# Transformer layer: adaptive norm, two attention kinds, 32-expert MoE, final norm

A Trainium2 kernel in Tile, and a series of changes to it. Each change is traced through the code, then its result is given.

The kernel normalises and modulates the input, projects it with operands split into a high and a low float32r part, and runs 128 attention steps over eight head pairs, softmax with bias for the first four and a sigmoid scan for the rest. While a pair is being attended, `Units` feeds the next pair's projections and the later stages into the steps at a paced rate. Output projection, routing and 32 experts of up to `cap` rows follow, with a conditional overflow pass and a final normalisation. Most large SBUF tiles share the 49 slots of tag "u"; in PSUM, `wide` tiles use tag "S" and single banks tag "b". Tile generates every semaphore, and a tile keeps its slot until its last accessor is done.

## The inputs

The reference program's inputs, by name, type and shape:

~~~text
x: float32 [1, 1024, 1024]
c: float32 [1, 1024]
w_ada: float32 [1, 1024, 6144]
b_ada: float32 [1, 6144]
g_mix: float32 [1, 1024]
w_in: float32 [1, 1024, 3072]
g_dil_out: float32 [1, 512]
g_sb_out: float32 [1, 512]
w_out: float32 [1, 1024, 1024]
g_ffn: float32 [1, 1024]
w_group: float32 [1, 1024, 4]
w_expert: float32 [1, 1024, 32]
w_gate: float32 [1, 32, 1024, 512]
w_up: float32 [1, 32, 1024, 512]
w_down: float32 [1, 32, 512, 1024]
g_final: float32 [1024]
~~~

## The kernel

This version passes the check below. Parts that the changes do not touch are left out, as marked.

~~~python
import numpy as np
import concourse.bass as bass
import concourse.bacc as bacc
import concourse.tile as tile
from concourse import mybir
from concourse.bass_utils import run_bass_kernel_spmd
F32 = mybir.dt.float32
F32R = mybir.dt.float32r
BF16 = mybir.dt.bfloat16
I32 = mybir.dt.int32
U32 = mybir.dt.uint32
AF = mybir.ActivationFunctionType
ALU = mybir.AluOpType
AX = mybir.AxisListType
PSUM = bass.MemoryType.PSUM
DRAM = bass.MemoryType.DRAM
T = 1024
D = 1024
KT = 8
NE = 32
CAP = 96
EPS = 1e-6
NSLOT = 49
ROW = 1028
BIG = 1.0e30
L7 = 3
OSP = 24
LDS = [10, 11, 12, 13, 14, 15, 18, 24, 30, 36, 36]
PACE = 3
VADD = 2
XA, TA, DA = 6, 4, 5
LLX = 36
SLX = 4
LT = 24
PLO = ()
class Units:
    def __init__(self, items=()):
        self.items = [i if isinstance(i, tuple) else (i, 1, None) for i in items]
        self.total = sum(i[1] for i in self.items)
        self.spent = 0
    def upto(self, frac):
        while self.items and self.spent + self.items[0][1] / 2 <= frac * self.total:
            fn, cost, ready = self.items[0]
            if ready is not None and not ready():
                return
            self.items.pop(0)
            self.spent += cost
            fn()
    def take(self, n):
        for _ in range(n):
            fn, cost, _ = self.items.pop(0)
            self.spent += cost
            fn()
    def rest(self):
        self.take(len(self.items))
def build(nc, tc, I, out, cap=CAP):
    from contextlib import ExitStack
    ctx = ExitStack()
    pool = lambda name, bufs, **kw: ctx.enter_context(tc.tile_pool(name=name, bufs=bufs, **kw))
# ... lines 60 to 65 left out
    V, A, G, PE = nc.vector, nc.scalar, nc.gpsimd, nc.tensor
    GATE = [0]
    def load(dst, src):
        d = nc.sync.dma_start(dst, src)
        if not GATE[0]:
            return
        queue_after(d, act_now())
    def act_now():
        return next(i for i in reversed(nc.cur_bb.bb.instructions) if i.engine == mybir.EngineType.Activation)
    def queue_after(d, ins):
        tc.add_manual_dep(d.ins, ins.name, mybir.DependencyInfo(
            mybir.DependencyClass.Sync, mybir.DependencyReason.DATA), reason="order of transfers")
    def slot(name, dt=F32):
        return up.tile([128, ROW], dt, name=name, tag="u")[:, :1024]
    def bank(name, shape=(128, 512)):
        return pB.tile(list(shape), F32, name=name, tag="b")
    def wide(name):
        return pS.tile([128, 1024], F32, name=name, tag="S")
    def f32(ap):
        return ap.bitcast(F32)
    ident = cp.tile([128, 128], F32, name="ident")
    identb = cp.tile([128, 128], BF16, name="identb")
    negb = cp.tile([128, 128], BF16, name="negb")
    trib = cp.tile([128, 128], BF16, name="trib")
    onesb = cp.tile([128, 128], BF16, name="onesb")
    ones = cp.tile([128, 128], F32, name="ones")
    iot = cp.tile([128, NE], F32, name="iot")
    tid = cp.tile([128, KT], I32, name="tid")
    cols = cp.tile([128, 80], F32, name="cols")
    wr = cp.tile([128, KT, 36], F32, name="wr")
    eps = cp.tile([128, 1], F32, name="eps")
    nc.sync.dma_start(cols, I["cols"])
    nc.sync.dma_start(ident, I["ident"])
    G.memset(eps, EPS)
    G.memset(ones, 1.0)
    G.memset(onesb, 1.0)
    modc = cp.tile([128, 48], F32, name="modc")
    amix = cp.tile([128, KT], F32, name="amix")
    affn = cp.tile([128, KT], F32, name="affn")
# ... lines 105 to 107 left out
    def rsqrt(dst, ss, n, scale):
        t = sp.tile([128, 4, n], F32, name="rs", tag="rs%d" % n)
        v, h, u, q = (t[:, i] for i in range(4))
        V.tensor_scalar(v, ss, scale, EPS, op0=ALU.mult, op1=ALU.add)
        V.tensor_scalar(q.bitcast(I32), v.bitcast(I32), -0.5, 1597463007.0, op0=ALU.mult, op1=ALU.add)
        V.tensor_scalar(h, v, -0.5, None, op0=ALU.mult)
        for i in range(3):
            if n == 1:
                V.scalar_tensor_tensor(u, q, h, q, op0=ALU.mult, op1=ALU.mult)
            else:
                V.tensor_mul(u, q, q)
                V.tensor_mul(u, u, h)
            V.scalar_tensor_tensor(dst if i == 2 else q, u, 1.5, q, op0=ALU.add, op1=ALU.mult)
# ... lines 121 to 131 left out
    def ada(v, k):
        w = slot(f"wada{v}_{k}")
        r = v * 1024 + k * 128
        load(w, I["w_adaT"][r:r + 128, :])
        return w
    def ada_red(w, v, k):
        V.tensor_tensor_reduce(w, w, sc, op0=ALU.mult, op1=ALU.add, scale=1.0, scalar=0.0,
                               accum_out=modc[:, v * 8 + k:v * 8 + k + 1])
    def load_wqk(i):
        raw = slot(f"wqk{i}")
        load(raw, I["wqk"][i])
        return raw
    def load_wv(m, s):
        raw = slot(f"wv{m}_{s}")
        load(raw, I["wv"][m, :, s * 1024:(s + 1) * 1024])
        return raw
    wa, wraw = {}, {}
    for k in range(KT):
        wa[k] = (ada(1, k), ada(0, k))
        if k == 0:
            wraw[0], wraw[1], wraw[2] = load_wqk(0), load_wqk(1), load_wv(0, 0)
        elif k == 2:
            wraw[3] = load_wv(0, 1)
    sq = [slot("xsq0")] + [slot(f"xsq{k}") for k in range(1, KT)]
    for k in range(KT):
        A.activation(sq[k], xT[k], AF.Square)
        if k:
            V.tensor_add(sq[0], sq[0], sq[k])
# ... lines 160 to 162 left out
    def mod_k(k):
        ada_red(wa[k][0], 1, k)
        ada_red(wa[k][1], 0, k)
        V.tensor_add(mod3[:, 0:2, k], mod3[:, 0:2, k], bad3[:, 0:2, k])
        V.scalar_tensor_tensor(amix[:, k:k + 1], modc[:, 8 + k:9 + k], 1.0, g_mix[:, k:k + 1],
                               op0=ALU.add, op1=ALU.mult)
    mod_k(0)
    rx = cp.tile([128, KT], F32, name="rx")
    rsqrt(rx, ssx, KT, 1.0 / D)
    Rps = wide("Rps")
    dgs = slot("dgs")
# ... lines 174 to 178 left out
    for i in range(4):
        hi, lo = slot(f"w0_{i}h", F32R), slot(f"w0_{i}l", F32R)
        if i == 3:
            Rb = slot("Rb")
            A.activation(Rb, Rps, AF.Copy)
        A.activation(hi, wraw[i], AF.Copy)
        (G if i > 1 else V).tensor_sub(lo, wraw[i], f32(hi))
        wsp[i] = [w.rearrange("p (k c) -> p k c", k=KT if i < 2 else 4) for w in (hi, lo)]
# ... lines 187 to 189 left out
    acc = dp.tile([T, D], F32, name="acc")
    rows = dp.tile([4, 1024], F32, name="rows")
    def ada_units():
        us = []
        st = {}
        def fetch(v, k):
            st[v, k] = ada(v, k)
        def red(v, k):
            ada_red(st[v, k], v, k)
        order = [(v, k) for v in (2, 4, 3, 5) for k in range(KT)]
        for i, (v, k) in enumerate(order):
            us.append(lambda v=v, k=k: (fetch(v, k), red(v, k)))
        def fin():
            V.tensor_add(modc[:, 16:48], modc[:, 16:48], b_ada[:, 16:48])
            V.scalar_tensor_tensor(affn, modc[:, 32:40], 1.0, g_ffn, op0=ALU.add, op1=ALU.mult)
            for i, src in enumerate((modc[:, 16:24], affn, modc[:, 24:32], modc[:, 40:48])):
                nc.sync.dma_start(rows[i].rearrange("(k p) -> p k", p=128), src)
        us.append(fin)
        return us
    def split(raw, name, hi=A, lo=V):
        h = slot(name + "h", F32R)
        l = slot(name + "l", F32R)
        (A.copy if hi is A else hi.tensor_copy)(h, raw)
        lo.tensor_sub(l, raw, f32(h))
        return h, l
    QK = {}
    def qk_alloc(p, which):
        if which == 0:
            QK[p] = dict(sa=slot(f"sa{p}", F32R), sb=slot(f"sb{p}", F32R))
        else:
            QK[p].update(ka=slot(f"ka{p}", F32R), kb=slot(f"kb{p}", F32R), kl=slot(f"kl{p}", F32R))
    def qk_evac(p, which, c, ps):
        t = QK[p]
        if which == 0:
            A.activation(t["sa"][0:64, c], ps[0:64], AF.Copy)
            A.activation(t["sb"][64:128, c], ps[64:128], AF.Copy)
            V.tensor_sub(t["sa"][64:128, c], ps[0:64], f32(t["sa"][0:64, c]))
            V.tensor_sub(t["sb"][0:64, c], ps[64:128], f32(t["sb"][64:128, c]))
        else:
            A.activation(t["ka"][0:64, c], ps[0:64], AF.Copy)
            A.activation(t["kb"][64:128, c], ps[64:128], AF.Copy)
            V.tensor_sub(t["kl"][0:64, c], ps[0:64], f32(t["ka"][0:64, c]))
            V.tensor_sub(t["kl"][64:128, c], ps[64:128], f32(t["kb"][64:128, c]))
            A.activation(t["ka"][64:128, c], ps[0:64], AF.Copy)
            A.activation(t["kb"][0:64, c], ps[64:128], AF.Copy)
    def qk_units(p):
        st = {}
        def fetch(which):
            st["raw", which] = load_wqk(2 * p + which)
        def prep(which):
            hi, lo = split(st.pop(("raw", which)), f"w{which}{p}")
            st[which] = (hi.rearrange("p (k c) -> p k c", k=KT), lo.rearrange("p (k c) -> p k c", k=KT))
        def mm(which, half, k0):
            if k0 == 0:
                if half == 0:
                    qk_alloc(p, which)
                st["ps"] = bank(f"pj{p}_{which}_{half}")
            ps = st["ps"]
            hi, lo = st[which]
            c = slice(half * 512, half * 512 + 512)
            for k in (k0, k0 + 1):
                PE.matmul(ps, hi[:, k, :], hh[k][:, c], start=(k == 0), stop=False)
                PE.matmul(ps, hi[:, k, :], hl[k][:, c], start=False, stop=False)
                PE.matmul(ps, lo[:, k, :], hh[k][:, c], start=False, stop=(k == KT - 1))
            if k0 == 6:
                qk_evac(p, which, c, ps)
        out = []
        for which in (0, 1):
            ms = [(lambda w=which, h=h, k=k0: mm(w, h, k)) for h in (0, 1) for k0 in (0, 2, 4, 6)]
            out.append((lambda w=which: fetch(w), lambda w=which: prep(w), ms))
        return out
    VV = {}
    def v_units(m):
        st = {}
        def fetch():
            for s in (0, 1):
                st["raw", s] = load_wv(m, s)
        def prep():
            for s in (0, 1):
                hi, lo = split(st.pop(("raw", s)), f"wv{m}_{s}", hi=V)
                st["h", s] = hi.rearrange("p (k c) -> p k c", k=4)
                st["l", s] = lo.rearrange("p (k c) -> p k c", k=4)
        def mm(tt, k0):
            if k0 == 0:
                if tt == 0:
                    VV[m] = [slot(f"v{m}_{s}").rearrange("p (t c) -> p t c", t=4) for s in (0, 1)]
                st["ps"] = bank(f"pv{m}_{tt}", (128, 256))
            ps = st["ps"]
            c = slice(tt * 128, tt * 128 + 128)
            for k in range(k0, k0 + 4):
                wh, wl = st["h", k // 4][:, k % 4], st["l", k // 4][:, k % 4]
                PE.matmul(ps, hh[k][:, c], wh, start=(k == 0), stop=False)
                PE.matmul(ps, hh[k][:, c], wl, start=False, stop=False)
                PE.matmul(ps, hl[k][:, c], wh, start=False, stop=(k == KT - 1))
            if k0 == 4:
                A.activation(VV[m][tt // 4][:, tt % 4], ps, AF.Copy)
        return [(fetch, prep, [(lambda t=tt, k=k0: mm(t, k)) for tt in range(KT) for k0 in (0, 4)])]
    oT_dram = dp.tile([4, 128, 4, 256], F32, name="oT_dram")
    osum = {}
    OT, OG, r_out, Bt = {}, {}, {}, {}
    ready = set()
    S, P, PT = {}, {}, {}
    def info(s):
        p, i = divmod(s, 16)
        if p == KT - 1:
            return p, 2 * (3 - i // 4) + i % 4 // 2, i % 2, False
        return p, i // 2, i % 2, p < 4
    def load_bias(p):
        for hd in (0, 1):
            Bt[p, hd] = slot(f"B{p}_{hd}")
            load(Bt[p, hd], I["bias"][2 * p + hd])
    def qk(s_):
        p, qb, hd, dil = info(s_)
        t = QK[p]
        L = T - 128 * qb
        s = wide(f"S{s_}")
        S[s_] = s
        q = slice(qb * 128, qb * 128 + 128)
        sq, kk = (t["sa"], t["ka"]) if hd == 0 else (t["sb"], t["kb"])
        r = slice(0, 64) if hd == 0 else slice(64, 128)
        for c0 in range(0, L, 512):
            n = min(512, L - c0)
            kc = slice(qb * 128 + c0, qb * 128 + c0 + n)
            o = s[:, c0:c0 + n]
            last = dil or c0 > 0
            PE.matmul(o, sq[:, q], kk[:, kc], start=True, stop=False)
            PE.matmul(o, sq[r, q], t["kl"][r, kc], start=False, stop=last)
            if not last:
                PE.matmul(s[:, 0:128], identb, negb, start=False, stop=True)
    def soft_a(s_):
        p, qb, hd, dil = info(s_)
        L = T - 128 * qb
        s = S.pop(s_)[:, :L]
        e = slot(f"P{s_}")
        P[s_] = [e]
        if dil:
            e = e[:, :L]
            st = sp.tile([128, 4], F32, name=f"st{s_}", tag="st", bufs=4)
            V.tensor_tensor_reduce(e, s, Bt[p, hd][:, :L], op0=ALU.add, op1=ALU.min, scale=-0.125,
                                   scalar=BIG, accum_out=st[:, 0:1])
            A.activation(e, e, AF.Exp, bias=st[:, 0:1], scale=-1.0, accum_out=st[:, 2:3])
            P[s_].append(st)
        else:
            k = slot(f"K{s_}")
            A.activation(k[:, :L], s, AF.Sigmoid, scale=-0.125)
            A.activation(e[:, :L], s, AF.Sigmoid, scale=0.125)
            P[s_].append(k)
    def soft_b(s_):
        p, qb, hd, dil = info(s_)
        L = T - 128 * qb
        b, k = P[s_]
        if dil:
            V.reciprocal(k[:, 3:4], k[:, 2:3])
            V.tensor_scalar_mul(b[:, :L], b[:, :L], k[:, 3:4])
        else:
            V.tensor_tensor_scan(k[:, :L], k[:, :L], k[:, :L], 1.0, op0=ALU.mult, op1=ALU.bypass)
            V.tensor_mul(b[:, 1:L], b[:, 1:L], k[:, 0:L - 1])
    def trans(s_):
        p, qb, hd, dil = info(s_)
        g, qo = qb // 2, qb % 2
        nj = KT - 2 * g
        if qo == 0:
            PT[p, g, hd] = [slot(f"PT{s_}_{x}").rearrange("p (j q) -> p j q", j=4)
                            for x in range((nj + 3) // 4)]
        e = P.pop(s_)[0]
        for x in range((nj + 3) // 4):
            j0, j1 = max(4 * x, qo), min(4 * x + 4, nj)
            if j1 <= j0:
                continue
            tp = bank(f"tp{s_}_{x}").rearrange("p (j q) -> p j q", j=4)
            for jl in range(j0, j1):
                PE.transpose(tp[:, jl - 4 * x, :], e[:, (jl - qo) * 128:(jl - qo) * 128 + 128], ident)
            dst = PT[p, g, hd][x][:, j0 - 4 * x:j1 - 4 * x, qo * 128:qo * 128 + 128]
            if dil or (s_ + x) % 4 == 0:
                A.activation(dst, tp[:, j0 - 4 * x:j1 - 4 * x, :], AF.Copy)
            else:
                V.tensor_copy(dst, tp[:, j0 - 4 * x:j1 - 4 * x, :])
    def pv(p, g):
        nj = KT - 2 * g
        ps = bank(f"o{p}_{g}", (128, 256))
        if p >= 4:
            if p == 4:
                OG[g] = slot(f"og{g}").rearrange("p (i q) -> p i q", i=4)
            dst = OG[g][:, p - 4]
        else:
            if g == 0:
                OT[p] = slot(f"oT{p}").rearrange("p (g q) -> p g q", g=4)
            dst = OT[p][:, g]
        order = list(range(1, nj)) + [0]
        pt = [PT.pop((p, g, hd)) for hd in (0, 1)]
        for n, jl in enumerate(order):
            j = 2 * g + jl
            w = 256 if jl else 128
            for hd in (0, 1):
                c = (p % 2) * 128 + hd * 64
                PE.matmul(ps[hd * 64:hd * 64 + 64, 0:w], VV[p // 2][j // 4][:, j % 4, c:c + 64],
                          pt[hd][jl // 4][:, jl % 4, 0:w],
                          start=(n == 0), stop=(n == nj - 1))
        A.activation(dst, ps, AF.Copy)
        squares(p, g, dst)
        if p == 7:
            split_o(1, g, OG.pop(g), slice(3, 4))()
        elif p < 4 and g == 3:
            nc.sync.dma_start(oT_dram.rearrange("g r i q -> r i g q")[:, p], OT.pop(p))
    def squares(p, g, src):
        grp = p // 4
        if p % 4 == 0 and grp not in osum:
            osum[grp] = slot(f"osum{grp}").rearrange("p (g q) -> p g q", g=4)
        if p % 4 == 0:
            G.tensor_mul(osum[grp][:, g], src, src)
        else:
            sq = sp.tile([128, 256], F32, name=f"osq{p}_{g}", tag="osq", bufs=1)
            G.tensor_mul(sq, src, src)
            G.tensor_add(osum[grp][:, g], osum[grp][:, g], sq)
    for grp in (0, 1):
        r_out[grp] = cp.tile([128, KT], F32, name=f"r_out{grp}")
    def norm_tiles(grp, t0, t1):
        ss = bank(f"sso{grp}_{t0}", (128, KT))
        for tt in range(t0, t1):
            PE.matmul(ss[:, tt:tt + 1], osum[grp][:, tt // 2, tt % 2 * 128:tt % 2 * 128 + 128], ones[:, 0:1],
                      start=True, stop=True)
        rsqrt(r_out[grp][:, t0:t1], ss[:, t0:t1], t1 - t0, 1.0 / 512)
    bc = {}
    WO, OS, X1 = {}, {}, {}
    def load_bc(i, name):
        bc[name] = slot("bc_" + name)
        load(bc[name], rows[i:i + 1, :].broadcast_to([128, 1024]))
    def load_wo(k):
        WO[k] = slot(f"wo{k}")
        load(WO[k], I["w_out"][k * 128:(k + 1) * 128, :])
    def gate_wo(k, eng):
        eng.tensor_mul(WO[k], WO[k], bc["gate"])
    def split_wo(k):
        raw = WO[k]
        hi, lo = WO[k] = (slot(f"wo{k}h", F32R), slot(f"wo{k}l", F32R))
        A.activation(hi, raw, AF.Copy, scale=g_out[:, k:k + 1])
        return lambda: V.scalar_tensor_tensor(lo, raw, g_out[:, k:k + 1], f32(hi), op0=ALU.mult, op1=ALU.subtract)
    OS = {}
    def load_o(g):
        OT["d", g] = slot(f"oTr{g}").rearrange("p (i q) -> p i q", i=4)
        load(OT["d", g], oT_dram[g])
    def split_o(grp, g, raw, part=slice(0, 4)):
        if (grp, g) not in OS:
            OS[grp, g] = tuple(slot(f"o{grp}{g}{n}", F32R).rearrange("p (i q) -> p i q", i=4) for n in "hl")
        hi, lo = OS[grp, g]
        A.activation(hi[:, part], raw[:, part], AF.Copy)
        return lambda: V.tensor_sub(lo[:, part], raw[:, part], f32(hi[:, part]))
    def load_x1(tt, src):
        X1[tt] = slot(f"x1_{tt}")
        load(X1[tt], src[tt * 128:tt * 128 + 128, :])
# ... lines 440 to 453 left out
    def x1_store(tt):
        nc.sync.dma_start(acc[tt * 128:tt * 128 + 128, :], X1.pop(tt))
    TL = [6, 7, 4, 5, 2, 3, 0, 1]
    def out_units():
        us = []
        put = lambda f, cost=0: us.append((f, cost, None))
        low = {}
        def start():
            GATE[0] = 1
            load_bc(0, "gate")
            for k in range(4):
                load_wo(k)
            load_o(3)
            load_o(2)
            for tt in TL[:2]:
                load_x1(tt, I["x"])
        def wsplit(k):
            low["w", k] = split_wo(k)
        def osplit(g):
            low["o", g] = split_o(0, g, OT.pop(("d", g)))
        put(start)
        put(lambda: None, 2)
        put(lambda: gate_wo(0, V))
        put(lambda: gate_wo(1, G))
        put(lambda: osplit(3))
        put(lambda: (wsplit(0), gate_wo(2, V)), 1)
        put(lambda: (low.pop(("o", 3))(), low.pop(("w", 0))(), wsplit(1), gate_wo(3, G)), 1)
        put(lambda: (low.pop(("w", 1))(), wsplit(2)), 1)
        put(lambda: (low.pop(("w", 2))(), wsplit(3)), 1)
        put(lambda: low.pop(("w", 3))())
        for n, tt in enumerate(TL):
            k, g = 4 + n // 2, tt // 2
            put(lambda t=tt: out_mm(0, t, 0), 2)
            if n + 2 < KT:
                put(lambda t=TL[n + 2]: load_x1(t, I["x"]))
            if n % 2 == 0:
                put(lambda k=k: load_wo(k))
                if g > 0:
                    put(lambda g=g: osplit(g - 1))
            else:
                put(lambda k=k: gate_wo(k, G))
                if g > 1:
                    put(lambda g=g: load_o(g - 2))
            put(lambda t=tt: out_mm(0, t, 1), 2)
            if n % 2 == 0:
                if g > 0:
                    put(lambda g=g: low.pop(("o", g - 1))())
                if k > 4:
                    put(lambda k=k: low.pop(("w", k - 1))())
            else:
                put(lambda k=k: wsplit(k))
            put(lambda t=tt: x1_store(t))
        put(lambda: low.pop(("w", 7))())
        return us
    h2d = dp.tile([T, ROW], F32, name="h2d")
    lst = dp.tile([cap * NE, 1], I32, name="lst")
    ini = cp.tile([cap, NE], I32, name="ini")
    G.memset(ini, 4095)
    nc.sync.dma_start(lst.rearrange("(s e) c -> s (e c)", e=NE), ini)
    csum = cp.tile([128, NE], BF16, name="csum")
    G.memset(csum, 0.0)
    wov = cp.tile([128, NE, KT], F32, name="wov")
    lg8s = [cp.tile([128, 8], F32, name=f"lg8_{i}") for i in (0, 1)]
    for t8 in lg8s:
        G.memset(t8, -BIG)
    R = {}
    scat = []
    def small(tt, shape, name, dt=F32):
        return sp.tile([128] + list(shape), dt, name=f"{name}{tt}", tag=name)
# ... lines 523 to 532 left out
    def logits(tt):
        h2T = R[tt]
        lt = bank(f"lt{tt}", (36, 128))
        for k in range(KT):
            PE.matmul(lt, wr[:, k, :], h2T[:, k * 128:(k + 1) * 128], start=(k == 0), stop=(k == KT - 1))
        lts = h2T[:36, 0:128]
        A.activation(lts, lt, AF.Copy)
        R[tt] = lts
# ... lines 541 to 614 left out
    def norm2(tt):
# ... lines 616 to 619 left out
        ss2 = sp.tile([128, 2], F32, name=f"ss2_{tt}", tag="ss2")
        r2 = sp.tile([128, 1], F32, name=f"r2_{tt}", tag="r2")
# ... lines 622 to 624 left out
        H2[tt] = (x1, h2, ss2, r2)
    def norm2b(tt, late):
        c = slice(tt * 128, tt * 128 + 128)
        x1, h2, ss2, r2 = H2[tt]
# ... lines 629 to 636 left out
    EW, ES, XE, ST = {}, {}, {}, {}
# ... lines 638 to 663 left out
    def split_to(n):
        while splitted[0] < min(n, len(wseq)):
            o = wseq[splitted[0]]
            ES[o] = split(EW.pop(o), "es%s%d_%d" % o, lo=G if splitted[0] % 12 in PLO else V)
            splitted[0] += 1
    PRE = [0]
    def end_units():
        p0 = lambda f: (f, 0, None)
        us = [p0(lambda: (load_bc(1, "a"), load_bc(2, "sh"), load_x1(TL[0], acc), load_x1(TL[1], acc)))]
        for n in range(KT + 3):
            rdy = (lambda g=TL[n] // 2: g in ready) if n < KT else None
            if n < KT:
                us.append((lambda t=TL[n]: out_mm(1, t, 0), 2, rdy))
                if n + 2 < KT:
                    us.append(p0(lambda t=TL[n + 2]: load_x1(t, acc)))
            if 1 <= n <= KT:
                us.append(p0(lambda t=TL[n - 1], n=n: norm2b(t, n >= KT - 1)))
            if 2 <= n < KT + 2:
                us.append((lambda t=TL[n - 2]: logits(t), 1, None))
            if n < KT:
                us.append((lambda t=TL[n]: (out_mm(1, t, 1), norm2(t)), 2, None))
            if 2 <= n < KT + 2:
                us.append(p0(lambda t=TL[n - 2]: route1(t)))
            if 1 <= n <= KT:
                us.append((lambda t=TL[n - 1]: route0(t), 0.5, None))
            if n >= 3:
                us.append(p0(lambda t=TL[n - 3]: route2(t)))
                us.append(p0(lambda t=TL[n - 3]: route3(t)))
            us.append(p0(lambda n=n: load_to(LOADS[n])))
        return us
    LOADS = LDS
    jobs = {0: qk_units(1), 1: qk_units(2) + v_units(1), 2: qk_units(3), 3: qk_units(4) + v_units(2),
            4: qk_units(5), 5: qk_units(6) + v_units(3), 6: qk_units(7), 7: []}
    flat = [(p, j) for p in range(KT) for j in jobs[p]]
    work = {p: [] for p in range(KT)}
    seq = []
    for n, (p, (fetch, prep, ms)) in enumerate(flat):
        seq.append((p, fetch, prep, ms))
    for n, (p, fetch, prep, ms) in enumerate(seq):
        items = list(ms)
        h = len(items) // 2
        if n + 1 < len(seq):
            items.insert(h, seq[n + 1][2])
        if n + 2 < len(seq):
            items.insert(1, seq[n + 2][1])
        work[p] += items
    for k in range(KT):
        a = slot(f"hh{k}", F32R)
        b = slot(f"hl{k}", F32R)
        (V if k == 0 else G).tensor_mul(xT[k], xT[k], Rb)
        V.tensor_scalar(xT[k], xT[k], amix[:, k:k + 1], modc[:, k:k + 1], op0=ALU.mult, op1=ALU.add)
        A.activation(a, xT[k], AF.Copy)
        if k + 1 < KT:
            mod_k(k + 1)
# ... lines 718 to 722 left out
        if k == 6:
            seq[0][2]()
        hh.append(a)
        hl.append(b)
        for i in (0, 1):
            hi, lo = wsp[i]
            for half in (0, 1):
                c = slice(half * 512, half * 512 + 512)
                ps = pw[i][:, c]
                PE.matmul(ps, hi[:, k, :], a[:, c], start=(k == 0), stop=False)
                PE.matmul(ps, lo[:, k, :], a[:, c], start=False, stop=False)
                PE.matmul(ps, hi[:, k, :], b[:, c], start=False, stop=(k == KT - 1))
        wh, wl = (w[:, k % 4] for w in wsp[2 + k // 4])
        for tt in range(KT):
            c = slice(tt * 128, tt * 128 + 128)
            ps = pb[tt // 2][:, (tt % 2) * 256:(tt % 2) * 256 + 256]
            PE.matmul(ps, a[:, c], wh, start=(k == 0 and tt % 2 == 0), stop=False)
            PE.matmul(ps, a[:, c], wl, start=False, stop=False)
            PE.matmul(ps, b[:, c], wh, start=False, stop=(k == KT - 1 and tt % 2 == 1))
    au = ada_units()
    for i, u in enumerate(au):
        work[i // 11].insert(3 * (i % 11) + 2, u)
    ou = out_units()
    OSPLIT = OSP
    work[6] += ou[:OSPLIT]
    work[7] = ou[OSPLIT:] + end_units()
    nc.sync.dma_start(wr, I["wr"])
    cst = slot("cst")
    nc.sync.dma_start(cst[:, 0:256], I["masks"])
    V.tensor_copy(negb, cst[:, 0:128])
    V.tensor_copy(trib, cst[:, 128:256])
# ... lines 754 to 757 left out
    for i in range(4):
        (V.tensor_copy if i % 2 else A.copy)(VV[0][i // 2][:, 2 * (i % 2):2 * (i % 2) + 2],
                                             pb[i].rearrange("p (t c) -> p t c", t=2))
    for which in (0, 1):
        qk_alloc(0, which)
        for half in (0, 1):
            c = slice(half * 512, half * 512 + 512)
            qk_evac(0, which, c, pw[which][:, c])
    units = Units(work[0])
    units.take(5)
    NS = 128
    LAG = 2
    pend, last, fresh, late = list(range(NS)), [], set(), []
    for s_ in range(NS + L7 + 1):
        if s_ < NS:
            p, i = divmod(s_, 16)
            wgt = [0.35 + (T - 128 * info(16 * p + j)[1]) / 1024 for j in range(16)]
            tot = sum(wgt)
            if i == 0 and p:
                units.rest()
                units = Units(work[p])
            if i == 0 and p < 3:
                load_bias(p + 1)
            qk(s_)
            soft_a(s_)
        if 1 <= s_ <= NS:
            soft_b(s_ - 1)
        if s_ < NS:
            units.upto((sum(wgt[:i]) + 0.5 * wgt[i]) / tot)
        ready.update(fresh)
        fresh.clear()
        todo = [t for t in pend if t <= s_ - (L7 if t >= 112 else LAG)]
        for fn in late:
            fn()
        late.clear()
        for t in todo:
            trans(t)
            pend.remove(t)
            pp, qb, hd, dil = info(t)
            if pp == 7 and qb % 2 == 1 and hd == 0:
                late.append(split_o(1, qb // 2, OG[qb // 2], slice(0, 3)))
        if s_ < NS:
            units.upto(sum(wgt[:i + 1]) / tot)
        else:
            units.upto(1.0)
        for t in last:
            pp, qb, hd, dil = info(t)
            if qb % 2 == 1 and hd == 1:
                pv(pp, qb // 2)
                if pp == 7:
                    fresh.add(qb // 2)
        last = todo
        if s_ == 64 + 8:
            norm_tiles(0, 0, KT)
    ready.update(fresh)
    units.rest()
    load_bc(3, "gate2")
    ls = cp.tile([cap, NE], I32, name="ls")
    G.dma_start(ls, lst.rearrange("(s e) c -> s (e c)", e=NE))
    def load_x(e):
        xe = up.tile([128, ROW], F32, name=f"xe{e}", tag="u")
        G.memset(xe[:cap], 0.0)
        g = G.indirect_dma_start(out=xe[:cap], out_offset=None, in_=h2d[:],
                                 in_offset=bass.IndirectOffsetOnAxis(ap=ls[:, e:e + 1], axis=0),
                                 bounds_check=T - 1, oob_is_err=False)
        XE[e] = xe
        if e == 1:
            after[0] = g.ins
    def xpose(e):
        xe = XE.pop(e)
        xh, xl = slot(f"xh{e}", F32R), slot(f"xl{e}", F32R)
        xh = xh[:, :KT * cap].rearrange("p (k t) -> p k t", k=KT)
        xl = xl[:, :KT * cap].rearrange("p (k t) -> p k t", k=KT)
        for s in (0, 1):
            tp = bank(f"xp{e}_{s}", (128, 4, cap))
            for i in range(4):
                k = 4 * s + i
                PE.transpose(tp[:, i, :], xe[:cap, k * 128:(k + 1) * 128], ident[:cap, :cap])
            A.activation(xh[:, 4 * s:4 * s + 4], tp, AF.Copy)
            V.tensor_sub(xl[:, 4 * s:4 * s + 4], tp, f32(xh[:, 4 * s:4 * s + 4]))
        wt = sp.tile([cap, 1], F32, name=f"wt{e}", tag="wt", bufs=3)
# ... lines 839 to 841 left out
    def mm3(ps, ah, al, o, i, n):
        hi, lo = ES.pop(o)
        for a, w, first, last in ((ah, hi, i == 0, False), (ah, lo, False, False), (al, hi, False, i == n - 1)):
            for c in (0, 512):
                PE.matmul(ps[:cap, c:c + 512], a[:, i, :], w[:, c:c + 512], start=first, stop=last)
    def gate_up(e, k):
        st = ST[e]
        if k == 0:
            st["gu"] = wide(f"gu{e}")
        mm3(st["gu"], st["xh"], st["xl"], ("G", e, k), k, KT)
        if k == KT - 1:
            ps = st.pop("gu")
            act = slot(f"act{e}")
            A.activation(act[:cap, 0:512], ps[:cap, 0:512], AF.Silu)
            V.tensor_mul(act[:cap, 0:512], act[:cap, 0:512], ps[:cap, 512:1024])
            st["act"] = act
    def act_t(e):
        st = ST[e]
        act = st.pop("act")
        at = slot(f"at{e}", F32R)
        st["ah"] = at[:, 0:4 * cap].rearrange("p (k t) -> p k t", k=4)
        st["al"] = at[:, 512:512 + 4 * cap].rearrange("p (k t) -> p k t", k=4)
        tp = bank(f"ap{e}", (128, 4, cap))
        for f in range(4):
            PE.transpose(tp[:, f, :], act[:cap, f * 128:(f + 1) * 128], ident[:cap, :cap])
        A.activation(st["ah"], tp, AF.Copy)
        V.tensor_sub(st["al"], tp, f32(st["ah"]))
    def down(e, f):
        st = ST[e]
        if f == 0:
            st["y"] = wide(f"y{e}")
        mm3(st["y"], st["ah"], st["al"], ("D", e, f), f, 4)
    def finish(e):
        st = ST.pop(e)
        ps = st["y"]
        ys = slot(f"ys{e}")
        if e < NE - 1:
            A.activation(ys[:cap], ps[:cap], AF.Copy, scale=st["wt"])
            (G if e < NE - 2 else V).tensor_mul(ys[:cap], ys[:cap], bc["gate2"][:cap])
            add_rows(e, ys)
        else:
            V.scalar_tensor_tensor(ys[:cap], ps[:cap], st["wt"], bc["gate2"][:cap], op0=ALU.mult, op1=ALU.mult)
            V.tensor_add(XL[:cap], XL[:cap], ys[:cap])
            f_square(-1, XL, cap)
            ST["last"] = ys
    def add_rows(e, ys):
        G.indirect_dma_start(out=acc[:], out_offset=bass.IndirectOffsetOnAxis(ap=ls[:, e:e + 1], axis=0),
                             in_=ys[:cap], in_offset=None, bounds_check=T - 1, oob_is_err=False,
                             compute_op=ALU.add)
    ssf = cp.tile([128, KT + 1], F32, name="ssf")
    rf = cp.tile([128, KT + 1], F32, name="rf")
    FX, FY = [], {}
    def f_load():
        for tt in range(KT):
            x = slot(f"fx{tt}")
            nc.sync.dma_start(x, acc[tt * 128:tt * 128 + 128, :])
            FX.append(x)
        G.memset(XL[:cap], 0.0)
        G.indirect_dma_start(out=XL[:cap], out_offset=None, in_=acc[:],
                             in_offset=bass.IndirectOffsetOnAxis(ap=ls[:, NE - 1:NE], axis=0),
                             bounds_check=T - 1, oob_is_err=False)
        G.memset(ssf, 1.0)
    def f_square(tt, x, n=128):
        FY[tt] = slot(f"fy{tt}")
        A.activation(FY[tt][:n], x[:n], AF.Square, accum_out=ssf[:n, tt + 1:tt + 2])
    def f_out(tt):
        x, y = FX[tt], FY.pop(tt)
        if tt not in (1, 3, 5):
            V.scalar_tensor_tensor(y, x, rf[:, tt + 1:tt + 2], gf, op0=ALU.mult, op1=ALU.mult)
        else:
            A.activation(y, x, AF.Copy, scale=rf[:, tt + 1:tt + 2])
            G.tensor_mul(y, y, gf)
        nc.sync.dma_start(out[tt * 128:tt * 128 + 128, :], y)
    LL, SL = LLX, SLX
    load_x(0)
    load_x(1)
    load_x(2)
    split_to(SL)
    xpose(0)
    for o in order:
        kind, e, i = o
        if kind in "GD":
            load_to(max(loaded[0], wpos[o] + LL - wpos[o] * LT // len(wseq)))
            split_to(wpos[o] + SL)
        if kind == "G":
            gate_up(e, i)
        elif kind == "X":
            xpose(e)
            if e + 2 < NE:
                load_x(e + 2)
        elif kind == "T":
            act_t(e)
        elif kind == "D":
            down(e, i)
        else:
            finish(e)
            if e == NE - 2:
                XL, gf = slot("xlast"), slot("gf")
                nc.sync.dma_start(gf, I["g_final"].broadcast_to([128, 1024]))
                f_load()
        if e == NE - 1 and kind == "D" and i == 3:
            for tt in range(4):
                f_square(tt, FX[tt])
    rsqrt(rf[:, 0:5], ssf[:, 0:5], 5, 1.0 / D)
    for tt in range(4, KT):
        f_square(tt, FX[tt])
    f_out(1)
    f_out(0)
    f_out(3)
    f_out(2)
    y = FY.pop(-1)
    V.scalar_tensor_tensor(y[:cap], XL[:cap], rf[:cap, 0:1], gf[:cap], op0=ALU.mult, op1=ALU.mult)
    rsqrt(rf[:, 5:9], ssf[:, 5:9], 4, 1.0 / D)
    for tt in range(4, KT):
        f_out(tt)
    G.indirect_dma_start(out=out[:], out_offset=bass.IndirectOffsetOnAxis(ap=ls[:, NE - 1:NE], axis=0),
                         in_=y[:cap], in_offset=None, bounds_check=T - 1, oob_is_err=False)
    cnt = bank("cnt", (128, NE))
    PE.matmul(cnt, onesb, csum, start=True, stop=True)
    cmax = cp.tile([128, 1], F32, name="cmax")
    cmi = cp.tile([128, 1], I32, name="cmi")
    V.reduce_max(cmax, cnt, axis=AX.X)
    V.tensor_copy(cmi, cmax)
    wovd = dp.tile([128, NE, KT], F32, name="wovd")
    rv = nc.values_load(cmi[0:1, 0:1], min_val=0, max_val=T)
    with tc.If(rv > cap):
        add_rows(NE - 1, ST.pop("last"))
        nc.sync.dma_start(wovd, wov)
        with tc.For_i(0, NE, 1) as e:
            ow = [slot(f"ow{c}") for c in range(12)]
            for c in range(12):
                nc.sync.dma_start(ow[c], I["we"][bass.ds(e, 1), :, c * 1024:(c + 1) * 1024].rearrange("o p c -> (o p) c"))
            wc = sp.tile([128, KT], F32, name="wc")
            nc.sync.dma_start(wc, wovd[:, bass.ds(e, 1), :].rearrange("p o t -> p (o t)"))
            work2 = [[slot(f"o{n}{i}") for n in ("x", "xt", "act", "ys", "ac")] for i in (0, 1)]
            for tt in range(KT):
                c = slice(tt * 128, tt * 128 + 128)
                x, xt, act, y, a = work2[tt % 2]
                nc.sync.dma_start(x, h2d[c, 0:1024])
                for s in (0, 1):
                    tp = bank(f"oxp{tt}_{s}")
                    for i in range(4):
                        k = 4 * s + i
                        PE.transpose(tp[:, i * 128:(i + 1) * 128], x[:, k * 128:(k + 1) * 128], ident)
                    V.tensor_copy(xt[:, s * 512:(s + 1) * 512], tp)
                ps = wide(f"ogu{tt}")
                for k in range(KT):
                    for o in (0, 512):
                        PE.matmul(ps[:, o:o + 512], xt[:, k * 128:(k + 1) * 128], ow[k][:, o:o + 512],
                                  start=(k == 0), stop=(k == KT - 1))
                A.activation(act[:, 0:512], ps[:, 0:512], AF.Silu)
                V.tensor_mul(act[:, 0:512], act[:, 0:512], ps[:, 512:1024])
                tp = bank(f"oap{tt}")
                for f in range(4):
                    PE.transpose(tp[:, f * 128:(f + 1) * 128], act[:, f * 128:(f + 1) * 128], ident)
                V.tensor_copy(act[:, 512:1024], tp)
                py = wide(f"oy{tt}")
                for f in range(4):
                    for o in (0, 512):
                        PE.matmul(py[:, o:o + 512], act[:, 512 + f * 128:512 + (f + 1) * 128],
                                  ow[8 + f][:, o:o + 512], start=(f == 0), stop=(f == 3))
                V.scalar_tensor_tensor(y, py, wc[:, tt:tt + 1], bc["gate2"], op0=ALU.mult, op1=ALU.mult)
                nc.sync.dma_start(a, acc[c, :])
                V.tensor_add(a, a, y)
                nc.sync.dma_start(acc[c, :], a)
        gf = slot("ogf")
        nc.sync.dma_start(gf, I["g_final"].broadcast_to([128, 1024]))
        fx = []
        for tt in range(KT):
            x = slot(f"ofx{tt}")
            nc.sync.dma_start(x, acc[tt * 128:tt * 128 + 128, :])
            fx.append(x)
        for tt in range(KT):
            x = fx[tt]
            y = slot(f"ofy{tt}")
            ss = sp.tile([128, 2], F32, name=f"ssf_{tt}", tag="ssf")
            A.activation(y, x, AF.Square, accum_out=ss[:, 0:1])
            rsqrt(ss[:, 1:2], ss[:, 0:1], 1, 1.0 / D)
            V.scalar_tensor_tensor(y, x, ss[:, 1:2], gf, op0=ALU.mult, op1=ALU.mult)
            nc.sync.dma_start(out[tt * 128:tt * 128 + 128, :], y)
    ctx.close()
def constants():
# ... lines 1024 to 1032 left out
    tri = (p < f).astype(np.float64)
    return dict(
        bias=bias.astype(np.float32),
        masks=np.ascontiguousarray(np.concatenate([neg, tri], axis=1).astype(np.float32)),
        ident=np.eye(128, dtype=np.float32),
    )
def layout(x, c, w_ada, b_ada, g_mix, w_in, g_dil_out, g_sb_out, w_out, g_ffn,
           w_group, w_expert, w_gate, w_up, w_down, g_final):
    a = lambda v: np.asarray(v, dtype=None)
    x, c, w_ada, b_ada, g_mix, w_in = map(a, (x, c, w_ada, b_ada, g_mix, w_in))
    g_dil_out, g_sb_out, w_out, g_ffn = map(a, (g_dil_out, g_sb_out, w_out, g_ffn))
    w_group, w_expert, w_gate, w_up, w_down, g_final = map(
        a, (w_group, w_expert, w_gate, w_up, w_down, g_final))
    cc = np.ascontiguousarray
    xr = cc(x[0, ::-1])
# ... lines 1048 to 1064 left out
    arrays = dict(x=xr, xT=cc(xr.T), c=cc(c.reshape(1, 1024)), w_adaT=cc(w_ada[0].T), cols=cols,
                  wqk=cc(wqk), wv=cc(wv), w_out=cc(w_out[0]), wr=cc(wr), we=cc(we),
                  g_final=cc(g_final.reshape(1, 1024)))
    arrays.update(constants())
    return arrays
def kernel(**inputs):
    arrays = layout(**inputs)
    nc = bacc.Bacc("TRN2", target_bir_lowering=False, num_devices=1)
    I = {k: nc.dram_tensor(k, v.shape, mybir.dt.from_np(v.dtype), kind="ExternalInput").ap()
         for k, v in arrays.items()}
    out = nc.dram_tensor("out", (T, D), F32, kind="ExternalOutput").ap()
# ... lines 1076 to 1082 left out
~~~

## The check

Each version is built for the chip and then run in the instruction-level simulator with its race detector on. The run must end, and the outputs must be finite and agree with the reference within bounds. A version can fail by a data race (a PSUM bank conflict among them), a semaphore race, a deadlock, NaN or inf, wrong values, a read of memory that it has not written, or a refusal by the build. The simulator fills memory that was never written with NaN and refuses most reads of bytes that still belong to an earlier tile. Tile gives a tile its slot at its first write; tiles of one tag take their slots in the order in which the code first writes them, while other ready work may be reordered; a deadlock over slots is found when the kernel is built.

## Change 1, to the kernel above

~~~diff
--- before.py
+++ after.py
@@ -882,7 +882,7 @@
         else:
             V.scalar_tensor_tensor(ys[:cap], ps[:cap], st["wt"], bc["gate2"][:cap], op0=ALU.mult, op1=ALU.mult)
             V.tensor_add(XL[:cap], XL[:cap], ys[:cap])
-            f_square(-1, XL, cap)
+            f_square(KT, XL, cap)
             ST["last"] = ys
     def add_rows(e, ys):
         G.indirect_dma_start(out=acc[:], out_offset=bass.IndirectOffsetOnAxis(ap=ls[:, e:e + 1], axis=0),
@@ -901,15 +901,18 @@
                              in_offset=bass.IndirectOffsetOnAxis(ap=ls[:, NE - 1:NE], axis=0),
                              bounds_check=T - 1, oob_is_err=False)
         G.memset(ssf, 1.0)
+        gf = slot("gf")
+        nc.sync.dma_start(gf, I["g_final"].broadcast_to([128, 1024]))
+        return gf
     def f_square(tt, x, n=128):
         FY[tt] = slot(f"fy{tt}")
-        A.activation(FY[tt][:n], x[:n], AF.Square, accum_out=ssf[:n, tt + 1:tt + 2])
+        A.activation(FY[tt][:n], x[:n], AF.Square, accum_out=ssf[:n, tt:tt + 1])
     def f_out(tt):
         x, y = FX[tt], FY.pop(tt)
-        if tt not in (1, 3, 5):
-            V.scalar_tensor_tensor(y, x, rf[:, tt + 1:tt + 2], gf, op0=ALU.mult, op1=ALU.mult)
+        if tt % 2 == 0:
+            V.scalar_tensor_tensor(y, x, rf[:, tt:tt + 1], gf, op0=ALU.mult, op1=ALU.mult)
         else:
-            A.activation(y, x, AF.Copy, scale=rf[:, tt + 1:tt + 2])
+            A.activation(y, x, AF.Copy, scale=rf[:, tt:tt + 1])
             G.tensor_mul(y, y, gf)
         nc.sync.dma_start(out[tt * 128:tt * 128 + 128, :], y)
     LL, SL = LLX, SLX
@@ -936,24 +939,21 @@
         else:
             finish(e)
             if e == NE - 2:
-                XL, gf = slot("xlast"), slot("gf")
-                nc.sync.dma_start(gf, I["g_final"].broadcast_to([128, 1024]))
-                f_load()
+                XL = slot("xlast")
+                gf = f_load()
         if e == NE - 1 and kind == "D" and i == 3:
             for tt in range(4):
                 f_square(tt, FX[tt])
-    rsqrt(rf[:, 0:5], ssf[:, 0:5], 5, 1.0 / D)
+            rsqrt(rf[:, 0:4], ssf[:, 0:4], 4, 1.0 / D)
+            for tt in range(4):
+                f_out(tt)
     for tt in range(4, KT):
         f_square(tt, FX[tt])
-    f_out(1)
-    f_out(0)
-    f_out(3)
-    f_out(2)
-    y = FY.pop(-1)
-    V.scalar_tensor_tensor(y[:cap], XL[:cap], rf[:cap, 0:1], gf[:cap], op0=ALU.mult, op1=ALU.mult)
-    rsqrt(rf[:, 5:9], ssf[:, 5:9], 4, 1.0 / D)
+    rsqrt(rf[:, 4:9], ssf[:, 4:9], 5, 1.0 / D)
     for tt in range(4, KT):
         f_out(tt)
+    y = FY.pop(KT)
+    V.scalar_tensor_tensor(y[:cap], XL[:cap], rf[:cap, KT:KT + 1], gf[:cap], op0=ALU.mult, op1=ALU.mult)
     G.indirect_dma_start(out=out[:], out_offset=bass.IndirectOffsetOnAxis(ap=ls[:, NE - 1:NE], axis=0),
                          in_=y[:cap], in_offset=None, bounds_check=T - 1, oob_is_err=False)
     cnt = bank("cnt", (128, NE))
~~~

The change renumbers the `ssf` and `rf` columns so that `XL` uses column `KT`, moves the `gf` load into `f_load`, and finishes row tiles 0 to 3 inside the expert loop. Two things are to be checked: whether every `ssf` and `rf` element is written before its reader under the new numbering, and whether `gf`, `FX`, `XL` and `FY` tiles all get slots in their new first-write order.

`ssf` has `KT + 1` = 9 columns, and `G.memset(ssf, 1.0)` in `f_load` writes all of them. At ("D", 31, 3) `f_square` fills columns 0 to 3, then `rsqrt(rf[:, 0:4], ssf[:, 0:4], 4, 1.0 / D)`, then four `f_out` calls read `rf` columns 0 to 3. `finish(31)` writes column 8 on 96 rows; the other 32 keep 1.0. Columns 4 to 7 are filled before `rsqrt(rf[:, 4:9], ssf[:, 4:9], 5, 1.0 / D)`. The two calls cover all nine `rf` columns, each ahead of its reader.

The first writes are now `FX[0]` to `FX[7]`, `XL`, `gf`; the kernel above writes `gf`, `FX`, `XL`. Both are ten consecutive first writes of tag "u" with no reader of the ten among them, so the tenth meets the same live tiles in either order. After `down(31, 3)` has popped the last weight pair, those ten, `gate2`, nine `FY` and `ys31` make 21 of 49 slots even if none is freed. `f_out` rewrites `FY[tt]` in place and takes no slot.

Verdict: it passes the check.

Result: the version passed the check.

## Change 2, to the kernel above

This one passes the check and is taken as given; a later change starts from it.

~~~diff
--- before.py
+++ after.py
@@ -24,6 +24,14 @@
 ROW = 1028
 BIG = 1.0e30
 L7 = 3
+WG0 = 1.3
+WG1 = 1.0
+WG2 = 0.7
+DEF = 0
+ORD = ["qabupt", "qabutup", "qabutp"]
+ADAS = [(0, 11, 2, 3), (1, 11, 2, 3), (2, 11, 2, 3)]
+BI = 10
+LAG = 2
 OSP = 24
 LDS = [10, 11, 12, 13, 14, 15, 18, 24, 30, 36, 36]
 PACE = 3
@@ -212,7 +220,11 @@
         (A.copy if hi is A else hi.tensor_copy)(h, raw)
         lo.tensor_sub(l, raw, f32(h))
         return h, l
-    QK = {}
+    QK, evacs = {}, []
+    def flush():
+        for fn in evacs:
+            fn()
+        evacs.clear()
     def qk_alloc(p, which):
         if which == 0:
             QK[p] = dict(sa=slot(f"sa{p}", F32R), sb=slot(f"sb{p}", F32R))
@@ -228,10 +240,10 @@
         else:
             A.activation(t["ka"][0:64, c], ps[0:64], AF.Copy)
             A.activation(t["kb"][64:128, c], ps[64:128], AF.Copy)
+            A.activation(t["ka"][64:128, c], ps[0:64], AF.Copy)
+            A.activation(t["kb"][0:64, c], ps[64:128], AF.Copy)
             V.tensor_sub(t["kl"][0:64, c], ps[0:64], f32(t["ka"][0:64, c]))
             V.tensor_sub(t["kl"][64:128, c], ps[64:128], f32(t["kb"][64:128, c]))
-            A.activation(t["ka"][64:128, c], ps[0:64], AF.Copy)
-            A.activation(t["kb"][0:64, c], ps[64:128], AF.Copy)
     def qk_units(p):
         st = {}
         def fetch(which):
@@ -766,12 +778,11 @@
     units = Units(work[0])
     units.take(5)
     NS = 128
-    LAG = 2
     pend, last, fresh, late = list(range(NS)), [], set(), []
     for s_ in range(NS + L7 + 1):
         if s_ < NS:
             p, i = divmod(s_, 16)
-            wgt = [0.35 + (T - 128 * info(16 * p + j)[1]) / 1024 for j in range(16)]
+            wgt = [(WG0 if p < 4 else WG1 if p < 7 else WG2) + (T - 128 * info(16 * p + j)[1]) / 1024 for j in range(16)]
             tot = sum(wgt)
             if i == 0 and p:
                 units.rest()
~~~

## Change 3, on top of change 2

~~~diff
--- before.py
+++ after.py
@@ -264,7 +264,9 @@
                 PE.matmul(ps, hi[:, k, :], hl[k][:, c], start=False, stop=False)
                 PE.matmul(ps, lo[:, k, :], hh[k][:, c], start=False, stop=(k == KT - 1))
             if k0 == 6:
-                qk_evac(p, which, c, ps)
+                evacs.append(lambda: qk_evac(p, which, c, ps))
+                if not DEF:
+                    flush()
         out = []
         for which in (0, 1):
             ms = [(lambda w=which, h=h, k=k0: mm(w, h, k)) for h in (0, 1) for k0 in (0, 2, 4, 6)]
@@ -752,8 +754,12 @@
             PE.matmul(ps, a[:, c], wl, start=False, stop=False)
             PE.matmul(ps, b[:, c], wh, start=False, stop=(k == KT - 1 and tt % 2 == 1))
     au = ada_units()
-    for i, u in enumerate(au):
-        work[i // 11].insert(3 * (i % 11) + 2, u)
+    i = 0
+    for p, n, at, step in ADAS:
+        for j in range(n):
+            work[p].insert(at + step * j, au[i + j])
+        i += n
+    assert i == len(au)
     ou = out_units()
     OSPLIT = OSP
     work[6] += ou[:OSPLIT]
@@ -786,37 +792,44 @@
             tot = sum(wgt)
             if i == 0 and p:
                 units.rest()
+                flush()
                 units = Units(work[p])
-            if i == 0 and p < 3:
+            if i == BI and p < 3:
                 load_bias(p + 1)
-            qk(s_)
-            soft_a(s_)
-        if 1 <= s_ <= NS:
-            soft_b(s_ - 1)
-        if s_ < NS:
-            units.upto((sum(wgt[:i]) + 0.5 * wgt[i]) / tot)
-        ready.update(fresh)
-        fresh.clear()
+        steps = ORD[0 if p < 4 else 1 if p < 7 else 2]
+        n = 0
         todo = [t for t in pend if t <= s_ - (L7 if t >= 112 else LAG)]
-        for fn in late:
-            fn()
-        late.clear()
-        for t in todo:
-            trans(t)
-            pend.remove(t)
-            pp, qb, hd, dil = info(t)
-            if pp == 7 and qb % 2 == 1 and hd == 0:
-                late.append(split_o(1, qb // 2, OG[qb // 2], slice(0, 3)))
-        if s_ < NS:
-            units.upto(sum(wgt[:i + 1]) / tot)
-        else:
-            units.upto(1.0)
-        for t in last:
-            pp, qb, hd, dil = info(t)
-            if qb % 2 == 1 and hd == 1:
-                pv(pp, qb // 2)
-                if pp == 7:
-                    fresh.add(qb // 2)
+        for c in steps:
+            if c == "q" and s_ < NS:
+                qk(s_)
+            elif c == "a" and s_ < NS:
+                soft_a(s_)
+            elif c == "b" and 1 <= s_ <= NS:
+                soft_b(s_ - 1)
+            elif c == "f":
+                flush()
+            elif c == "u":
+                n += 1
+                units.upto((sum(wgt[:i]) + n / steps.count("u") * wgt[i]) / tot if s_ < NS else 1.0)
+            elif c == "t":
+                ready.update(fresh)
+                fresh.clear()
+                for fn in late:
+                    fn()
+                late.clear()
+                for t in todo:
+                    trans(t)
+                    pend.remove(t)
+                    pp, qb, hd, dil = info(t)
+                    if pp == 7 and qb % 2 == 1 and hd == 0:
+                        late.append(split_o(1, qb // 2, OG[qb // 2], slice(0, 3)))
+            elif c == "p":
+                for t in last:
+                    pp, qb, hd, dil = info(t)
+                    if qb % 2 == 1 and hd == 1:
+                        pv(pp, qb // 2)
+                        if pp == 7:
+                            fresh.add(qb // 2)
         last = todo
         if s_ == 64 + 8:
             norm_tiles(0, 0, KT)
~~~

The change drives each attention step from `ORD`, queues `qk_evac` through `evacs` with an immediate `flush` while `DEF` is 0, tabulates the ada insertions, and moves `load_bias` to step `BI`. Two things are to be checked: whether `PT` and `ready` are complete when `pv` and `out_mm` use them in each order, and whether `Bt` gets its slots and data before `soft_a` reads it.

In every order `last` is the `todo` of the step before, so its members have already passed `trans`. `pv(pp, qb // 2)` runs for the last of the four consecutive steps of its pair and group, so both `PT` lists are full; where "qabupt" puts `p` ahead of `t`, that `t` fills another key. For `p` = 7, `late` is emptied one step before `pv(7, g)`, which writes the last part through `split_o(...)()` before `fresh.add`. `ready.update(fresh)` follows at the next `t`, so `out_mm(1, ...)` passes `rdy` only with both parts emitted.

`load_bias(p + 1)` stands at `i == 10`, six steps before `soft_a` first reads those tiles, and Tile makes that read wait for the transfer. The fullest of the three loads is at `s_` = 26: 16 `hh` and `hl`, 10 `QK`, 3 `VV`, 4 split weights, 2 raw weights, 2 `Bt`, 2 `P`, 4 `PT`, `OT[1]` and `osum[0]` are 45 slots. Two new `Bt` and `P[26]` make 48 of 49, or 49 if `sc`, whose allocation is not printed, takes one, and `pv(1, 1)` returns four in that step.

Verdict: it passes the check.

Result: the version passed the check.

## Change 4, to the kernel above

~~~diff
--- before.py
+++ after.py
@@ -24,6 +24,7 @@
 ROW = 1028
 BIG = 1.0e30
 L7 = 3
+LAG = 2
 OSP = 24
 LDS = [10, 11, 12, 13, 14, 15, 18, 24, 30, 36, 36]
 PACE = 3
@@ -212,7 +213,11 @@
         (A.copy if hi is A else hi.tensor_copy)(h, raw)
         lo.tensor_sub(l, raw, f32(h))
         return h, l
-    QK = {}
+    QK, evacs = {}, []
+    def flush():
+        for fn in evacs:
+            fn()
+        evacs.clear()
     def qk_alloc(p, which):
         if which == 0:
             QK[p] = dict(sa=slot(f"sa{p}", F32R), sb=slot(f"sb{p}", F32R))
@@ -228,10 +233,10 @@
         else:
             A.activation(t["ka"][0:64, c], ps[0:64], AF.Copy)
             A.activation(t["kb"][64:128, c], ps[64:128], AF.Copy)
+            A.activation(t["ka"][64:128, c], ps[0:64], AF.Copy)
+            A.activation(t["kb"][0:64, c], ps[64:128], AF.Copy)
             V.tensor_sub(t["kl"][0:64, c], ps[0:64], f32(t["ka"][0:64, c]))
             V.tensor_sub(t["kl"][64:128, c], ps[64:128], f32(t["kb"][64:128, c]))
-            A.activation(t["ka"][64:128, c], ps[0:64], AF.Copy)
-            A.activation(t["kb"][0:64, c], ps[64:128], AF.Copy)
     def qk_units(p):
         st = {}
         def fetch(which):
@@ -252,7 +257,7 @@
                 PE.matmul(ps, hi[:, k, :], hl[k][:, c], start=False, stop=False)
                 PE.matmul(ps, lo[:, k, :], hh[k][:, c], start=False, stop=(k == KT - 1))
             if k0 == 6:
-                qk_evac(p, which, c, ps)
+                evacs.append(lambda: qk_evac(p, which, c, ps))
         out = []
         for which in (0, 1):
             ms = [(lambda w=which, h=h, k=k0: mm(w, h, k)) for h in (0, 1) for k0 in (0, 2, 4, 6)]
@@ -766,7 +771,6 @@
     units = Units(work[0])
     units.take(5)
     NS = 128
-    LAG = 2
     pend, last, fresh, late = list(range(NS)), [], set(), []
     for s_ in range(NS + L7 + 1):
         if s_ < NS:
@@ -775,6 +779,7 @@
             tot = sum(wgt)
             if i == 0 and p:
                 units.rest()
+                flush()
                 units = Units(work[p])
             if i == 0 and p < 3:
                 load_bias(p + 1)
@@ -782,6 +787,7 @@
             soft_a(s_)
         if 1 <= s_ <= NS:
             soft_b(s_ - 1)
+        flush()
         if s_ < NS:
             units.upto((sum(wgt[:i]) + 0.5 * wgt[i]) / tot)
         ready.update(fresh)
~~~

The change queues each `qk_evac` of `qk_units` in `evacs`, calls `flush` after `soft_b` and after `units.rest`, and moves two ACT copies ahead of the `kl` subtractions. Two things are to be checked: whether tag "b" banks written between a `pj` tile and its queued evacuation can all be granted, and whether every queued `qk_evac` is emitted before `qk` first reads that `QK[p]`.

The projection loop accumulates `pw[0]`, `pw[1]` (two banks each) and `pb[0]` to `pb[3]` together; the PSUM page of the Trainium skill gives eight banks, so tag "b" has four. Of `work[0]` to `work[5]`, the longest is `work[1]`: 20 + 18 + 11 = 49 units. A step's largest share is 1.35 / 14.6, so in these lists at most five units lie between two `flush` calls. Consecutive `k0 == 6` units, counting the `fetch` or `prep` between them, span six positions; in the last projections of `work[6]` they span five, where a step emits at most three projection units. One evacuation is queued and one further `pj` or `pv` tile open, so two banks stay for `tp` and `o` tiles, which are evacuated directly after their matmuls.

`qk_units(p)` sits in `work[p - 1]`. At `i` = 15 `upto` reaches fraction 1, and at `s_ = 16 * p` `units.rest()` and `flush()` precede `qk(s_)`. Each lambda holds its own call's `c` and `ps`, so all four evacuations of `QK[p]` are emitted ahead of the first matmul reading it.

Verdict: it passes the check.

Result: the version passed the check.

## Change 5, on top of change 3

~~~diff
--- before.py
+++ after.py
@@ -265,8 +265,6 @@
                 PE.matmul(ps, lo[:, k, :], hh[k][:, c], start=False, stop=(k == KT - 1))
             if k0 == 6:
                 evacs.append(lambda: qk_evac(p, which, c, ps))
-                if not DEF:
-                    flush()
         out = []
         for which in (0, 1):
             ms = [(lambda w=which, h=h, k=k0: mm(w, h, k)) for h in (0, 1) for k0 in (0, 2, 4, 6)]
~~~

The change removes the conditional `flush` in `mm` of `qk_units`, leaving queued evacuations to the `flush` calls in the main loop. Two things are to be checked: whether each `qk_evac` in `evacs` is emitted before `qk` reads that `QK[p]`, and whether the `pj` banks awaiting evacuation leave enough tag "b" slots for the banks first written before the next `flush` that runs.

`qk_units(p)` is in `work[p - 1]`, and at `s_ = 16 * p` `units.rest()` then `flush()` come before the "q" of that step. Every `qk_evac` is therefore emitted ahead of the `qk` that reads `QK[p]`.

No string in `ORD` contains "f", so that boundary `flush` is the only one. Tag "b" has four banks: `pw[0]` and `pw[1]`, accumulating together, take four of PSUM's eight. `work[0]` has 31 units, and `mm(1, 1, 0)` is the 25th, due once 31 times the fraction reaches 24.5. At `s_` = 11 the sum is 23.85 of 29.8, which gives 24.8. So "u" opens `pj1_1_1` while `pj1_0_0`, `pj1_0_1` and `pj1_1_0` await evacuation: four of four. "p" has nothing to do, and `trans(9)` asks for `tp9_0`.

Each `pj` bank is freed by a `qk_evac` writing `sa` to `kl`, tag "u" tiles emitted at `s_` = 16, after `PT9_0`. `PT9_0` is first written by the copy out of `tp9_0`. The circle is closed.

Verdict: it deadlocks.

Result: the version deadlocked.

~~~text
DeadlockException: Deadlock detected!
Tile tp9_0_1062 (needed by I-1063, InstMatmult from kernel.py::373) is waiting for a slot of tag 'b' of pool 'psB' (bufs=4); all of that tag's slots are held by pj1_0_0_679, pj1_0_1_800, pj1_1_0_878, pj1_1_1_1054.
If the tiles on a line above must be live at the same time, raise bufs= for their tag or give some of them another tag.
  line 1098, in kernel: with tile.TileContext(nc) as tc:
~~~

## Change 6, on top of change 3

~~~diff
--- before.py
+++ after.py
@@ -24,10 +24,8 @@
 ROW = 1028
 BIG = 1.0e30
 L7 = 3
-WG0 = 1.3
-WG1 = 1.0
-WG2 = 0.7
-DEF = 0
+WG = 0.35
+DEF =  1
 ORD = ["qabupt", "qabutup", "qabutp"]
 ADAS = [(0, 11, 2, 3), (1, 11, 2, 3), (2, 11, 2, 3)]
 BI = 10
@@ -788,7 +786,7 @@
     for s_ in range(NS + L7 + 1):
         if s_ < NS:
             p, i = divmod(s_, 16)
-            wgt = [(WG0 if p < 4 else WG1 if p < 7 else WG2) + (T - 128 * info(16 * p + j)[1]) / 1024 for j in range(16)]
+            wgt = [WG + (T - 128 * info(16 * p + j)[1]) / 1024 for j in range(16)]
             tot = sum(wgt)
             if i == 0 and p:
                 units.rest()
~~~

The change replaces `WG0`, `WG1` and `WG2` by one `WG` of 0.35 and sets `DEF` to 1, so `mm` in `qk_units` no longer calls `flush`. Two things are to be checked: whether the `flush` calls reached under `ORD` release `pj` banks before later tag "b" tiles need them, and whether tag "u" slots are freed in time under the new `units.upto` pacing.

With `DEF` at 1 `mm` never calls `flush`, and no string in `ORD` contains "f"; the only call left is at `i == 0 and p`. `pw[0]` and `pw[1]`, accumulating together, take four of PSUM's eight banks, leaving tag "b" four. `mm(1, 1, 0)` is the 25th of 31 units, due when 31 times the fraction reaches 24.5. With `WG` 0.35, step 10 reaches 11.725 / 14.6, which gives 24.9. Its "u" opens `pj1_1_1` beside `pj1_0_0`, `pj1_0_1` and `pj1_1_0`, all unevacuated: four of four. "p" follows with `last` = [7], so `pv(0, 1)` asks for bank `o0_1`.

Tag "u" is not short there: 16 `hh` and `hl`, 5 `QK[0]`, 2 `VV`, 4 `Bt`, 3 `P`, 4 `PT`, `OT[0]`, `osum[0]` and 5 weights are 41 of 49, or 42 if `sc`, whose allocation is not printed, takes one. Its order closes the circle. The evacuations write `sa` to `kl` at `s_` = 16, behind `PT8_0`; `PT8_0` is copied from `tp8_0`, a bank behind `o0_1`; and `o0_1` waits for a `pj` bank.

Verdict: it deadlocks.

Result: the version deadlocked.

~~~text
DeadlockException: Deadlock detected!
Tile o0_1_1030 (needed by I-1031, InstMatmult from kernel.py::397) is waiting for a slot of tag 'b' of pool 'psB' (bufs=4); all of that tag's slots are held by pj1_0_0_679, pj1_0_1_775, pj1_1_0_856, pj1_1_1_1023.
If the tiles on a line above must be live at the same time, raise bufs= for their tag or give some of them another tag.
  line 1098, in kernel: with tile.TileContext(nc) as tc:
~~~

## Change 7, on top of change 1

~~~diff
--- before.py
+++ after.py
@@ -973,11 +973,11 @@
                 nc.sync.dma_start(ow[c], I["we"][bass.ds(e, 1), :, c * 1024:(c + 1) * 1024].rearrange("o p c -> (o p) c"))
             wc = sp.tile([128, KT], F32, name="wc")
             nc.sync.dma_start(wc, wovd[:, bass.ds(e, 1), :].rearrange("p o t -> p (o t)"))
-            work2 = [[slot(f"o{n}{i}") for n in ("x", "xt", "act", "ys", "ac")] for i in (0, 1)]
             for tt in range(KT):
                 c = slice(tt * 128, tt * 128 + 128)
-                x, xt, act, y, a = work2[tt % 2]
+                x = slot(f"ox{tt}")
                 nc.sync.dma_start(x, h2d[c, 0:1024])
+                xt = slot(f"oxt{tt}")
                 for s in (0, 1):
                     tp = bank(f"oxp{tt}_{s}")
                     for i in range(4):
@@ -989,6 +989,7 @@
                     for o in (0, 512):
                         PE.matmul(ps[:, o:o + 512], xt[:, k * 128:(k + 1) * 128], ow[k][:, o:o + 512],
                                   start=(k == 0), stop=(k == KT - 1))
+                act = slot(f"oact{tt}")
                 A.activation(act[:, 0:512], ps[:, 0:512], AF.Silu)
                 V.tensor_mul(act[:, 0:512], act[:, 0:512], ps[:, 512:1024])
                 tp = bank(f"oap{tt}")
@@ -1000,7 +1001,9 @@
                     for o in (0, 512):
                         PE.matmul(py[:, o:o + 512], act[:, 512 + f * 128:512 + (f + 1) * 128],
                                   ow[8 + f][:, o:o + 512], start=(f == 0), stop=(f == 3))
+                y = slot(f"oys{tt}")
                 V.scalar_tensor_tensor(y, py, wc[:, tt:tt + 1], bc["gate2"], op0=ALU.mult, op1=ALU.mult)
+                a = slot(f"oac{tt}")
                 nc.sync.dma_start(a, acc[c, :])
                 V.tensor_add(a, a, y)
                 nc.sync.dma_start(acc[c, :], a)
~~~

The change drops `work2` from the overflow loop and takes fresh `x`, `xt`, `act`, `y` and `a` slots for each row tile `tt`. Two things are to be checked: whether the tag "u" slots suffice for these tiles while the twelve `ow` tiles and `bc["gate2"]` stay live, and whether each reused slot's last reader, including the store of `a` to `acc`, has finished before its next write.

Each trip of `tc.For_i(0, NE, 1)` writes twelve `ow` tiles, and the unrolled `tt` loop now calls `slot` five times in each of eight passes. That is 12 + 40 = 52 tiles of tag "u", where `work2` made 12 + 10 = 22; `NSLOT` is 49. A control-flow block is scheduled as one unit with no outside instruction between its own, and every trip repeats that schedule, so the slots for the tiles its body uses must be free, or already held by those tiles, when it starts. With 52 tiles the body claims the whole tag, all 49.

`load_bc(3, "gate2")` holds one slot from before the block, so at most 48 are free. Its reader `V.scalar_tensor_tensor(y, py, wc[:, tt:tt + 1], bc["gate2"], op0=ALU.mult, op1=ALU.mult)` stands inside the body. The block waits for the slot of `ys31`, which is written before the `If` and read in it by `add_rows` but not in the loop, and `ys31` is released only after the block has run.

Reuse inside the body is ordered: a tile is released after all its accessors, for `a` after `nc.sync.dma_start(acc[c, :], a)`. The loop never reaches that point, since `ow[0]` cannot be granted.

Verdict: it deadlocks.

Result: the version deadlocked.

~~~text
DeadlockException: Deadlock detected!
Tile ow0_13023 (needed by I-13011, BassTileLoopBlock from kernel.py::970) is waiting for a slot of tag 'u' of pool 'u' (bufs=49); only 2 of that tag's slots are held (by bc_gate2_6978, ys31_12945), but this control-flow block can't start until as many are free as its body uses.
If the tiles on a line above must be live at the same time, raise bufs= for their tag or give some of them another tag.
  line 1079, in kernel: with tile.TileContext(nc) as tc:
~~~
